# A change to a kernel

A Trainium2 kernel in raw Bass. Each change is traced through the code before it is run; then its result is given, and at the end why.

## The inputs

From the reference program:

~~~python
D_MODEL = 1024
BATCH = 1
SEQ = 1024
DEPTH = 1
DEC_BATCH = 8
DEC_SEQ = 8
PAST_LEN = 4096
PAGE_SIZE = 128
N_MEM = 256
D_CONV = 512
CONV_WIDTH = 31
N_HEADS = 8
HEAD_DIM = 64
D_ATT = N_HEADS * HEAD_DIM
N_IDX_HEADS = 8
IDX_DIM = 64
TOPK_MAX = 256
MEM_HEADS = 4
MEM_HEAD_DIM = 128
D_MEM = MEM_HEADS * MEM_HEAD_DIM
N_BRANCH = 3
D_FF = -(-8 * D_MODEL // (3 * 256)) * 256
Q_BLOCK = 128
EPS = 1e-6
NEG = -1e30
SPLITS = [2 * D_CONV, D_ATT, D_ATT, D_ATT, N_IDX_HEADS * IDX_DIM, IDX_DIM, N_IDX_HEADS, D_MEM, N_BRANCH * D_MODEL]
D_IN = sum(SPLITS)
kernel_name = 'hybrid_conv_dsa_mem_decoder_step'
_gather_rows = jax.vmap(lambda a, i: a[i])
_drawn_inputs = setup_inputs
def setup_inputs(seed: int = 0) -> dict:
    key = jax.random.key(seed)
    ks = jax.random.split(key, 32)
    f32 = jnp.float32
    n_pages = PAST_LEN // PAGE_SIZE
    n_used = DEC_BATCH * n_pages
    n_phys = n_used + max(1, n_used // 4)
    def nrm(k, shape, scale=1.0):
        return jax.random.normal(k, shape, f32) * scale
    def gain(k, shape):
        return 1.0 + 0.05 * jax.random.normal(k, shape, f32)
    page_table = jax.random.permutation(ks[0], n_phys)[:n_used].reshape(DEC_BATCH, n_pages).astype(jnp.int32)
    return {
        'x_prompt': nrm(ks[1], (BATCH, SEQ, D_MODEL)),
        'x_sample': nrm(ks[2], (DEC_BATCH, DEC_SEQ, D_MODEL)),
        'mem_prompt': nrm(ks[3], (BATCH, N_MEM, D_MODEL)),
        'cache_conv': nrm(ks[4], (DEPTH, DEC_BATCH, CONV_WIDTH - 1, D_CONV), 0.5),
        'cache_k': nrm(ks[5], (DEPTH, n_phys, PAGE_SIZE, N_HEADS, HEAD_DIM)),
        'cache_v': nrm(ks[6], (DEPTH, n_phys, PAGE_SIZE, N_HEADS, HEAD_DIM)),
        'cache_idx_k': nrm(ks[7], (DEPTH, n_phys, PAGE_SIZE, IDX_DIM)),
        'cache_mem_k': nrm(ks[8], (DEPTH, DEC_BATCH, N_MEM, MEM_HEADS, MEM_HEAD_DIM)),
        'cache_mem_v': nrm(ks[9], (DEPTH, DEC_BATCH, N_MEM, MEM_HEADS, MEM_HEAD_DIM)),
        'page_table': page_table,
        'g_mix': gain(ks[10], (DEPTH, D_MODEL)),
        'w_in': nrm(ks[11], (DEPTH, D_MODEL, D_IN), D_MODEL ** -0.5),
        'w_conv_dw': nrm(ks[12], (DEPTH, CONV_WIDTH, D_CONV), CONV_WIDTH ** -0.5),
        'b_conv_dw': nrm(ks[13], (DEPTH, D_CONV), 0.02),
        'g_conv_ln': gain(ks[14], (DEPTH, D_CONV)),
        'b_conv_ln': nrm(ks[15], (DEPTH, D_CONV), 0.02),
        'w_conv_out': nrm(ks[16], (DEPTH, D_CONV, D_MODEL), D_CONV ** -0.5),
        'w_att_out': nrm(ks[17], (DEPTH, D_ATT, D_MODEL), D_ATT ** -0.5),
        'g_mem': gain(ks[18], (DEPTH, D_MODEL)),
        'w_mem_kv': nrm(ks[19], (DEPTH, D_MODEL, 2 * D_MEM), D_MODEL ** -0.5),
        'w_mem_out': nrm(ks[20], (DEPTH, D_MEM, D_MODEL), D_MEM ** -0.5),
        'w_out': nrm(ks[21], (DEPTH, D_MODEL, D_MODEL), D_MODEL ** -0.5),
        'g_ffn': gain(ks[22], (DEPTH, D_MODEL)),
        'w_ffn_in': nrm(ks[23], (DEPTH, D_MODEL, 2 * D_FF), D_MODEL ** -0.5),
        'w_ffn_out': nrm(ks[24], (DEPTH, D_FF, D_MODEL), D_FF ** -0.5),
        'g_final': gain(ks[25], (D_MODEL,)),
    }
def setup_inputs(seed=0):
    import zlib
    import numpy as np
    out = dict(_drawn_inputs(seed))
    spreads = {}
    factors = {'b_conv_dw': 4.23, 'g_conv_ln': 2.88, 'b_conv_ln': 7.965}
    for name, (base, spread) in spreads.items():
        noise = np.random.default_rng([zlib.crc32(name.encode()), seed]).standard_normal(out[name].shape)
        drawn = base * np.exp(spread * noise) if base else spread * noise
        out[name] = __import__('jax').numpy.asarray(drawn.astype(out[name].dtype))
    for name, factor in factors.items():
        out[name] = (out[name] * factor).astype(out[name].dtype)
    return out
~~~

## The kernel

This version passes the check below. Parts that the changes do not touch are left out, as marked.

~~~python
from contextlib import ExitStack, contextmanager
import concourse.bass as bass
from concourse import mybir
F32 = mybir.dt.float32
F32R = mybir.dt.float32r
BF16 = mybir.dt.bfloat16
I32 = mybir.dt.int32
ALU = mybir.AluOpType
ACT = mybir.ActivationFunctionType
AX = mybir.AxisListType.X
P = 128
D = 1024
KD = D // P
NB3 = 3
SEQ = 1024
NSEQ, TDEC = 8, 8
NS = NSEQ * TDEC
NT = SEQ + NS
QB = SEQ // P
# ... lines 20 to 24 left out
HEADS, HD = 8, 64
DA = HEADS * HD
IDXD = 64
MH, MD = 4, 128
# ... lines 29 to 36 left out
NEG = -1e30
# ... lines 38 to 41 left out
Z_Q, Z_K, Z_QI, Z_C = 0, 4, 8, 12
# ... lines 43 to 69 left out
        self.eng, self.sem, self.n = eng, sem, 0
# ... lines 71 to 75 left out
    def __init__(self, m, name, src, dst, gain, chunks, spans, sq, rstd, banks, src_ready=None):
        self.m, self.src, self.dst, self.gain, self.chunks, self.spans = m, src, dst, gain, chunks, spans
        self.sq, self.rstd, self.banks, self.src_ready = sq, rstd, banks, src_ready
# ... lines 79 to 154 left out
class SplitGemm:
    def __init__(self, m, ctx, name, segments, kc):
        self.m, self.segments = m, segments
        def sb(n, dt):
            return ctx.enter_context(m.nc.sbuf_tensor(name + n, [P, 2, kc, P], dt))
# ... lines 160 to 251 left out
def stage_constants(nc, m):
# ... lines 253 to 255 left out
    with nc.Block() as block:
        @block.sync
        def _(sp):
            for t, (a, w) in enumerate(TOKEN_TILES):
                src = m.x_prompt[a:a + w, :] if a < SEQ else m.x_sample[:, :]
# ... lines 261 to 298 left out
def stage_inputs(nc, m):
    with ExitStack() as ctx:
# ... lines 301 to 307 left out
        with nc.Block() as block:
# ... lines 309 to 328 left out
            def evac(eng, copy, g, done):
                for t, (a, w) in enumerate(tiles):
                    eng.wait_ge(turned, 2 * t + g + 1)
                    bank = m.B[(2 * t + g) % 4][:, :].rearrange("p (k n) -> p k n", k=4)[:, :, 0:w]
                    copy(xT[:, 4 * g:4 * g + 4, a:a + w], bank).then_inc(done, 1)
# ... lines 334 to 345 left out
def project(nc, m, name, slab_of, n_iter, dst_chunk, per=4, spans=SPANS, src=None, dst=None):
    src = m.hT if src is None else src
    dst = m.z if dst is None else dst
# ... lines 349 to 353 left out
    with ExitStack() as ctx:
        ring = ctx.enter_context(nc.sbuf_tensor(name + "_ring", [P, per, KD, 2 * P], F32))
        with nc.Block() as block:
# ... lines 357 to 381 left out
            def evac(eng, copy, half):
                eng.sem_inc(empty[half], 1)
                with rounds(eng, 0, n_iter) as i:
                    for s in range(per):
                        for n, (a, w) in enumerate(spans):
                            eng.wait_ge(full[half], i * (per * ns) + (s * ns + n + 1))
# ... lines 388 to 390 left out
                eng.wait_ge(empty[half], n_iter * per * ns + 1)
# ... lines 392 to 397 left out
def stage_memory_kv(nc, m, mkvT, mkv):
    with ExitStack() as ctx:
        memx = ctx.enter_context(nc.sbuf_tensor("memx", [P, 2, D], F32))
        memT = ctx.enter_context(nc.sbuf_tensor("memT", [P, KD, NMEM], F32))
# ... lines 402 to 432 left out
        project(nc, m, "memkv", lambda q: wcols(m.w_mem_kv, q * 256, 256), 2, 0, per=2, spans=[(0, NMEM)],
                src=memT, dst=mkvT)
# ... lines 435 to 454 left out
def stage_memory_attention(nc, m, mkvT, mkv):
# ... lines 456 to 458 left out
    with ExitStack() as ctx:
        ck = ctx.enter_context(nc.sbuf_tensor("memc_k", [P, 2, 2, 512], F32))
        cv = ctx.enter_context(nc.sbuf_tensor("memc_v", [P, 2, 2, 512], F32))
        ckT = ctx.enter_context(nc.sbuf_tensor("memc_kT", [P, 4, NMEM], F32))
        prob = ctx.enter_context(nc.sbuf_tensor("mem_prob", [P, 2, MH, NMEM], F32))
        pT = ctx.enter_context(nc.sbuf_tensor("mem_probT", [P, MH, 2, P], F32))
        top = ctx.enter_context(nc.sbuf_tensor("mem_top", [P, 2, 4], F32))
        total = ctx.enter_context(nc.sbuf_tensor("mem_total", [P, 2, 4], F32))
# ... lines 467 to 471 left out
        with nc.Block() as block:
# ... lines 473 to 526 left out
            def _(dve):
                link = Link(dve, s_ch)
                def negmax(i):
                    a, w, s = tiles[i]
                    if s is not None:
                        dve.wait_ge(s_kT, s + 1)
                        for g in range(2):
                            cp = nc.vector.tensor_copy(ckT[:, 2 * g:2 * g + 2, :],
                                                       m.B[4 + g][:, :].rearrange("p (h n) -> p h n", h=2))
                        cp.then_inc(s_kTe, 1)
# ... lines 537 to 544 left out
                    nc.vector.tensor_scalar(top[0:w, i % 2, :], top[0:w, i % 2, :], -scale, None,
                                            ALU.mult).then_inc(s_neg, 1)
# ... lines 547 to 581 left out
def stage_conv(nc, m):
    UL = CW - 1
    with ExitStack() as ctx:
        u = ctx.enter_context(nc.sbuf_tensor("u_prompt", [P, KC, UL + SEQ], F32))
        us = ctx.enter_context(nc.sbuf_tensor("u_sample", [P, KC, NSEQ, UL + TDEC], F32))
# ... lines 587 to 589 left out
        s_zero = m.sem("u_zeroed")
# ... lines 591 to 593 left out
        with ExitStack() as ring_ctx:
# ... lines 595 to 599 left out
            with nc.Block() as block:
                @block.sync
                def _(sp):
# ... lines 603 to 612 left out
                    sp.dma_start(m.o_cs[:, 0:UL - TDEC, :], m.cache_conv[:, TDEC:UL, :]).then_inc(stored, 16)
                    sp.wait_ge(s_te, 5)
                    for s in range(NSEQ):
                        sp.dma_start(m.o_cs[s, UL - TDEC:UL, :], utok[s * TDEC:(s + 1) * TDEC, 1, :]).then_inc(stored, 16)
                    sp.dma_start(m.o_cp[:, :], utok[P - UL:P, 0, :]).then_inc(stored, 16)
                    sp.wait_ge(stored, 16 * (NSEQ + 2))
# ... lines 619 to 661 left out
                def _(dve):
                    nc.vector.memset(u[:, :, 0:UL], 0.0).then_inc(s_zero, 1)
# ... lines 664 to 666 left out
                    for g in range(2):
                        dve.wait_ge(s_t, g + 2)
                        for c in range(KC):
                            cp = nc.vector.tensor_copy(us[:, c, 4 * g:4 * g + 4, 0:UL],
                                                       m.B[7 - g][:, c * HR:(c + 1) * HR]
                                                       .rearrange("p (s r) -> p s r", s=4))
                        cp.then_inc(s_te, 1)
# ... lines 674 to 687 left out
                    for n in range(2):
                        dve.wait_ge(s_t, n + 4)
                        rows = P if n == 0 else NS
                        nc.vector.tensor_copy(utok[0:rows, n, :], m.B[6 + n][0:rows, :]).then_inc(s_te, 1)
                    dve.wait_ge(s_te, 5)
                    dve.wait_ge(s_zero, 1)
# ... lines 694 to 706 left out
        with nc.Block() as block:
# ... lines 708 to 720 left out
            def _(dve):
                for k in range(CW):
                    for c in range(KC):
                        if k >= 1:
                            dve.wait_ge(tap, 2 * ((k - 1) * KC + c + 1))
                        for dst, src in ((acc[:, c, 0:SEQ], u[:, c, k:k + SEQ]),
                                         (acc[:, c, SEQ:NT].rearrange("p (s t) -> p s t", s=NSEQ),
                                          us[:, c, :, k:k + TDEC])):
                            if k == 0:
                                nc.vector.tensor_scalar(dst, src, wdw[:, c, 0:1], m.bdw_sb[:, c:c + 1],
                                                        ALU.mult, ALU.add).then_inc(tap, 1)
                            else:
                                nc.vector.scalar_tensor_tensor(out=dst, in0=src, scalar=wdw[:, c, k:k + 1], in1=dst,
                                                               op0=ALU.mult, op1=ALU.add).then_inc(tap, 1)
# ... lines 735 to 784 left out
def stage_rows(nc, m):
    ntile = QB + 1
    tiles = [(t * P, P) for t in range(QB)] + [(SEQ, NS)]
    with ExitStack() as ctx:
# ... lines 789 to 795 left out
        with nc.Block() as block:
            @block.sync
            def _(sp):
                for a in (0, IDXD):
                    sp.dma_start(w[:, :, a:a + IDXD], wcols(m.w_in, O_KI, IDXD)).then_inc(w_in, 16)
                sp.dma_start(w[:, :, 2 * IDXD:], wcols(m.w_in, O_WI, HEADS)).then_inc(w_in, 16)
                sp.dma_start(m.branch_spill[:, S_C:S_C + KC, :], m.z[:, Z_C:Z_C + KC, :]).then_inc(stored, 16)
                for t, (a, n) in enumerate(tiles):
                    sp.wait_ge(s_kte, t + 1)
                    dst = m.o_kp[a:a + n, :] if a < SEQ else m.o_ks[:, :]
                    sp.dma_start(dst, krow[0:n, t % 2, :]).then_inc(k_out[t % 2], 16)
                    sp.wait_ge(s_kwe, t + 1)
                    dst = m.o_ip[a:a + n, :] if a < SEQ else m.o_is[:, :]
                    sp.dma_start(dst, m.kiw[0:n, t, 0:IDXD]).then_inc(stored, 16)
# ... lines 810 to 834 left out
            def _(act):
                for n, (a, cw) in enumerate(SPANS):
                    act.wait_ge(s_ki, n + 1)
                    nc.scalar.copy(m.kiT[:, a:a + cw], m.B[n][:, 0:cw]).then_inc(s_kie, 1)
                for t, (a, n) in enumerate(tiles):
# ... lines 840 to 842 left out
                    nc.scalar.copy(krow[0:n, t % 2, :], m.B[3 + t % 2][0:n, :]).then_inc(s_kte, 1)
                act.wait_ge(s_kie, 3)
            @block.vector
            def _(dve):
                for t, (a, n) in enumerate(tiles):
                    dve.wait_ge(s_kw, t + 1)
                    nc.vector.tensor_copy(m.kiw[0:n, t, :], m.B[7][0:n, 0:IDXD + HEADS]).then_inc(s_kwe, 1)
# ... lines 850 to 855 left out
MOFF = [P * b * (b + 1) // 2 for b in range(QB + 1)]
# ... lines 857 to 860 left out
NPAIR = NSEQ // 2
# ... lines 862 to 865 left out
def stage_prompt_scores(nc, m):
    def sl(b):
        return prompt_scores(m, b)
    with ExitStack() as c1:
        steps = [(b, h) for b in range(FB, QB) for h in range(HEADS)]
        s_dots, s_relu, s_acc, s_split = m.sem("pidx_dots"), m.sem("pidx_relu"), m.sem("pidx_acc"), m.sem("h_split")
        with nc.Block() as block:
# ... lines 873 to 904 left out
            def _(dve):
                for n, (b, h) in enumerate(steps):
# ... lines 907 to 909 left out
                    if h == 0:
                        nc.vector.tensor_scalar(sl(b), relu[:, n % 2, 0:L], w, None, ALU.mult).then_inc(s_acc, 1)
                    else:
                        dve.wait_ge(s_acc, n)
                        nc.vector.scalar_tensor_tensor(out=sl(b), in0=relu[:, n % 2, 0:L], scalar=w, in1=sl(b),
                                                       op0=ALU.mult, op1=ALU.add).then_inc(s_acc, 1)
# ... lines 916 to 920 left out
def stage_select(nc, m, sscore):
    def sl(b):
        return prompt_scores(m, b)
    with ExitStack() as ctx:
# ... lines 925 to 931 left out
        with nc.Block() as block:
# ... lines 933 to 956 left out
            def _(act):
                def evac_values(r, s, r0):
# ... lines 959 to 967 left out
                    act.dma_start(m.o_vp.rearrange("(t p) n -> p t n", p=P)[:, 4 * s:4 * s + 4, bass.ds(r * (2 * P), 2 * P)],
                                  gate[:, s, 0:SEQ].rearrange("p (t n) -> p t n", n=2 * P)).then_inc(gate_out[s], 16)
# ... lines 970 to 981 left out
                act.dma_start(m.o_vs[:, :], m.vsamp[:, :]).then_inc(vs_out, 16)
# ... lines 983 to 986 left out
            def _(dve):
                link = Link(dve, s_set)
                for b in range(FB):
                    if b:
                        nc.vector.memset(m.mask[:, MOFF[b]:MOFF[b] + P * b], 0.0)
                    cp = nc.vector.tensor_copy(m.mask[:, MOFF[b] + P * b:MOFF[b + 1]], m.trib[:, :])
# ... lines 993 to 1053 left out
def stage_prompt_attend(nc, m):
# ... lines 1055 to 1057 left out
    with ExitStack() as ctx:
        prob = ctx.enter_context(nc.sbuf_tensor("att_prob", [P, 3, SEQ], F32))
        pT = ctx.enter_context(nc.sbuf_tensor("att_probT", [P, 2, QB, P], F32))
        top = ctx.enter_context(nc.sbuf_tensor("att_top", [P, 2], F32))
        negtop = ctx.enter_context(nc.sbuf_tensor("att_negtop", [P, 2], F32))
        total = ctx.enter_context(nc.sbuf_tensor("att_total", [P, 2, HEADS], F32))
        outn = ctx.enter_context(nc.sbuf_tensor("att_out", [P, DA], F32))
# ... lines 1065 to 1068 left out
        s_pv, s_inv, s_on = m.sem("att_pv"), m.sem("att_inv"), m.sem("att_normed")
        s_ot, s_oe = m.sem("att_out_turned"), m.sem("att_out_placed")
        high = [sum(1 for (b, _) in steps[:n] if b >= 4) for n in range(ns + 1)]
        with nc.Block() as block:
# ... lines 1073 to 1078 left out
            def _(pe):
# ... lines 1080 to 1116 left out
                def turn_out(b):
                    pe.wait_ge(s_on, b + 1)
# ... lines 1119 to 1121 left out
                    mm.then_inc(s_ot, 1)
# ... lines 1123 to 1132 left out
            def _(dve):
# ... lines 1134 to 1153 left out
                def finish(b):
                    dve.wait_ge(s_pv, 8 * (b + 1))
                    nc.vector.reciprocal(total[:, b % 2, :], total[:, b % 2, :]).then_inc(s_inv, 1)
                    dve.wait_ge(s_inv, b + 1)
                    if b >= 1:
                        dve.wait_ge(s_ot, b)
                    nc.vector.tensor_tensor(outn[:, :].rearrange("p (h d) -> p h d", h=HEADS),
                                            m.B[6 + b % 2][:, :].rearrange("p (h d) -> p h d", h=HEADS),
                                            total[:, b % 2, :].unsqueeze(2).to_broadcast([P, HEADS, HD]),
                                            ALU.mult).then_inc(s_on, 1)
                    dve.wait_ge(s_ot, b + 1)
# ... lines 1165 to 1175 left out
            def _(act):
# ... lines 1177 to 1184 left out
                for n in range(ns + 2):
                    if n >= 2:
                        low_half(n - 2)
                    if n < ns:
# ... lines 1189 to 1192 left out
                        if h == 0 and b >= 2:
                            act.wait_ge(s_on, b - 1)
                        base = 1024 * (n % 2)
                        nc.scalar.activation(prob[:, n % 3, 0:P * (b + 1)], m.BB[:, base:base + P * (b + 1)], ACT.Exp,
                                             bias=negtop[:, n % 2:n % 2 + 1], scale=scale,
                                             accum_out=total[:, b % 2, h:h + 1]).then_inc(s_exp, 1)
PPC = 4
NC2 = NPAGE // (2 * PPC)
def stage_sample_setup(nc, m):
    s_set, s_tr = m.sem("samp_setup"), m.sem("samp_spread_turned")
    with nc.Block() as block:
        @block.vector
        def _(dve):
            link = Link(dve, s_set)
            link(nc.vector.memset(m.q_idx[:, :, :], 0.0))
            for par in range(2):
                for h in range(HEADS):
                    o = (h % 2) * 64
                    src = m.z[o:o + 64, Z_QI + h // 2, SEQ:NT].rearrange("p (i a t) -> p i a t", a=2, t=TDEC)
                    nc.vector.tensor_copy(m.q_idx[par * 64:par * 64 + 64, :, par * 64 + h * TDEC:
                                                  par * 64 + (h + 1) * TDEC], src[:, :, par, :])
            spread = m.ident[0:64, 0:64].rearrange("p (g t) -> p g t", t=TDEC).unsqueeze(2).to_broadcast([64, 8, HEADS, TDEC])
            link(nc.vector.tensor_copy(m.spreadf[0:64, :].rearrange("p (g h t) -> p g h t", h=HEADS, t=TDEC), spread))
            dve.wait_ge(s_tr, 1)
            link(nc.vector.tensor_tensor(m.wpick[:, :, :], m.B[1][:, 0:NPAIR * HEADS].rearrange("p (i h) -> p i h", h=HEADS),
                                         m.headmask[:, :].unsqueeze(1).to_broadcast([P, NPAIR, HEADS]), ALU.mult))
            link(nc.vector.tensor_reduce(m.wcol[:, :], m.wpick[:, :, :], AX, ALU.add))
            for i in range(NPAIR):
                w = nc.vector.tensor_scalar(m.w_sel[:, i, :], m.B[0][:, i * 64:(i + 1) * 64], m.wcol[:, i:i + 1], None,
                                            ALU.mult)
            link(w)
        @block.tensor
        def _(pe):
            pe.wait_ge(s_set, 2)
            for i in range(NPAIR):
                mm = nc.tensor.transpose(m.B[0][:, i * 64:(i + 1) * 64], m.spreadf[0:64, i * P:(i + 1) * P],
                                         m.ident[0:64, 0:64])
                mm = nc.tensor.matmul(m.B[1][:, i * HEADS:(i + 1) * HEADS], m.spreadf[0:64, i * P:(i + 1) * P],
                                      m.kiw[0:NS, QB, IDXD:], start=True, stop=True)
            mm.then_inc(s_tr, 1)
def stage_sample_operands(nc, m):
    s_set = m.sem("samp_operands")
    with nc.Block() as block:
        @block.vector
        def _(dve):
# ... lines 1238 to 1251 stand in the diff
        NSL = 4
        page = ctx.enter_context(nc.sbuf_tensor("ik_page", [P, NSL, PPC, 2, IDXD], F32))
        kT = ctx.enter_context(nc.sbuf_tensor("ik_T", [P, 2, 512], F32))
        relu = ctx.enter_context(nc.sbuf_tensor("ik_relu", [P, 2, 512], F32))
        page_in = [[m.sem(f"ik_page_in_{e}{i}") for i in range(NSL)] for e in ("sync", "gpsimd", "scalar")]
        s_free, s_kev = m.sem("ik_page_free"), m.sem("ik_T_ready")
        s_dots, s_relu, s_ws = m.sem("ik_dots"), m.sem("ik_relu_s"), m.sem("ik_wsum")
        s_hev = [m.sem(f"ik_half_evac{i}") for i in range(2)]
        s_end = m.sem("ik_end")
        NQ = 2 * NPAIR
        with nc.Block() as block:
            def load_page(eng, arrived, r, q, g, par):
                hf, i = q // NPAIR, q % NPAIR
                at = r * PPC + ((2 * i + par) * NPAGE + hf * NC2 * PPC + g)
                phys = eng.value_load(m.pages[0:1, bass.ds(at, 1)], min_val=0, max_val=NPHYS - 1)
                eng.dma_start(page[:, q % NSL, g, par, :].rearrange("p (a d) -> p a d", a=1),
                              m.cache_idx_k[bass.ds(phys, 1)].rearrange("a p d -> p a d")).then_inc(arrived[q % NSL], 16)
            def load_pages(eng, par):
                with eng.Fori(0, NC2) as r:
                    for q in range(NQ):
                        eng.wait_ge(s_free, r * NQ + (q + 1))
# ... lines 1273 to 1281 left out
            def _(pe):
# ... lines 1283 to 1296 left out
                def wsum(r, q):
                    hf, i = q // NPAIR, q % NPAIR
                    pe.wait_ge(s_relu, r * NQ + (q + 3))
                    if i == 0:
                        pe.wait_ge(s_hev[hf], r + 1)
# ... lines 1302 to 1314 left out
                for i in range(NPAIR):
# ... lines 1316 to 1319 left out
                    nc.tensor.matmul(m.B[5][64:128, 0:NS], m.w_sel[:, i, :], relu[:, i % 2, 0:NS],
                                     start=(i == 0), stop=(i == NPAIR - 1)).then_inc(s_ws, 1)
# ... lines 1322 to 1343 left out
            def _(dve):
                nc.vector.memset(score[0:64, HALF:SW], NEG).then_inc(s_end, 1)
                for s, free in ((s_free, NSL), (s_kev, 2), (s_dots, 2), (s_relu, 2), (s_ws, 2), (s_hev[0], 1), (s_hev[1], 1)):
                    dve.sem_inc(s, free)
                with dve.Fori(0, NC2) as r:
                    for q in range(NQ):
# ... lines 1350 to 1352 left out
                        if q in (NPAIR + 1, NQ - 1):
                            hf = int(q == NQ - 1)
                            dve.wait_ge(s_ws, r * NQ + (NPAIR * hf + NPAIR + 2))
                            nc.vector.tensor_copy(score[hf * 64:hf * 64 + 64, bass.ds(r * 512, 512)],
                                                  m.B[4 + hf][hf * 64:hf * 64 + 64, :]).then_inc(s_hev[hf], 1)
                dve.wait_ge(s_ws, NC2 * NQ + NPAIR + 2)
                nc.vector.tensor_tensor(score[64:128, HALF:SW], m.B[5][64:128, 0:NS], m.newmask[64:128, :], ALU.add
                                        ).then_inc(s_end, 1)
                dve.wait_ge(s_end, 2)
def stage_sample_attend(nc, m):
    scale = HD ** -0.5
    NCH = 2 * NC2
# ... lines 1365 to 1376 stand in the diff
        k_in = [m.sem(f"k_page_in{i}") for i in range(NKP)]
        v_in = [m.sem(f"v_page_in{i}") for i in range(NVP)]
# ... lines 1379 to 1390 stand in the diff
            def load_values(eng, i, par):
                with eng.Fori(0, NCH) as r:
                    for k in range(PPC):
                        g = 2 * k + par
                        eng.wait_ge(s_vfree, r * NVP + (i * NCH * NVP + g + 1))
                        phys = eng.value_load(m.pages[0:1, bass.ds(r * PPC + ((2 * i + par) * NPAGE + k), 1)],
                                              min_val=0, max_val=NPHYS - 1)
                        eng.dma_start(vp[:, g, :].rearrange("p (a d) -> p a d", a=1),
# ... lines 1399 to 1401 left out
            def _(sp):
                sp.dma_start(m.z_back[:, :, :], m.branch_spill[:, :, :]).then_inc(branches_in, 16)
                for i in range(NPAIR):
                    with sp.Fori(0, NC2) as r:
                        for g in range(NG):
                            hf, par, pg = g // 8, g // 4 % 2, g % 4
                            sp.wait_ge(s_kfree, r * NG + (i * NC2 * NG + g + 1))
                            phys = page_number(sp, r, i, par, hf, pg)
# ... lines 1410 to 1419 left out
            def _(pe):
                def turn(r, i, gr):
                    for pg in range(4):
# ... lines 1423 to 1426 left out
                        for j in range(4):
                            mm = nc.tensor.transpose(m.B[pg][:, j * P:(j + 1) * P], kp[:, g % NKP, j * P:(j + 1) * P],
                                                     m.ident[:, :])
                        mm.then_inc(s_kfree, 1)
                def qk(r, i, gr):
                    hf, par = gr // 2, gr % 2
                    if par == 0:
                        pe.wait_ge(s_sev, r * 2 + (i * (NCH + 1) + hf + 1))
                        nc.tensor.matmul(m.B[4 + hf][:, :], m.spreadb[:, hf, i * P:(i + 1) * P],
                                         m.smask[:, bass.ds(r * 512, 512)], start=True, stop=False,
                                         skip_group_check=True)
# ... lines 1438 to 1445 stand in the diff
                        for gr in range(5):
                            if gr < 4:
                                turn(r, i, gr)
                            if gr >= 1:
                                qk(r, i, gr - 1)
                    pe.wait_ge(s_sev, (i + 1) * (NCH + 1))
                    nc.tensor.matmul(m.B[4][:, 0:NS], m.spreadb[:, 1, i * P:(i + 1) * P], m.smask[:, HALF:SW],
# ... lines 1453 to 1460 stand in the diff
                    for e in s_kev:
                        pe.wait_ge(e, (i + 1) * NC2 * NG // 2 + 2)
# ... lines 1463 to 1469 stand in the diff
                                                         m.ident[:, :])
                        else:
                            mm = nc.tensor.transpose(m.B[c % 2][0:NS, 0:P], S[c][:, 0:NS], m.ident[:, :])
# ... lines 1473 to 1495 stand in the diff
                            turn_p(c)
                        if c >= 1:
                            pv(c - 1)
# ... lines 1499 to 1507 stand in the diff
                for pg in (odd, 2 + odd):
                    g = gr * 4 + pg
                    eng.wait_ge(s_kfree, r * NG + (i * NC2 * NG + g + 1 + NKP))
                    copy(KT[par][:, :, pg * P:(pg + 1) * P], m.B[pg][:, :].rearrange("p (j n) -> p j n", j=4)
                         ).then_inc(s_kev[odd], 1)
            @block.scalar
            def _(act):
                for i in range(NPAIR):
                    if i:
                        act.wait_ge(s_pt, i * (NCH + 1))
                        act.wait_ge(s_pv, i)
                    with act.Fori(0, NC2) as r:
                        for gr in range(5):
                            if gr < 4:
                                key_evac(act, nc.scalar.copy, r, i, gr, 0)
                            if gr in (2, 4):
                                hf = gr // 2 - 1
                                act.wait_ge(s_qk, r * 4 + (i * NC2 * 4 + 2 * hf + 4))
                                nc.scalar.copy(m.z[:, bass.ds(r + (Z_K + hf * NC2), 1), 0:512],
                                               m.B[4 + hf][:, :].rearrange("p (a n) -> p a n", a=1)).then_inc(s_sev, 1)
                    act.wait_ge(s_chunk, i + 1)
                    nc.scalar.copy(S[NCH][:, 0:NS], m.B[4][:, 0:NS]).then_inc(s_sev, 1)
                    act.wait_ge(s_neg, i + 1)
                    act.wait_ge(s_sev, (i + 1) * (NCH + 1) + 2)
# ... lines 1532 to 1550 stand in the diff
                            if gr < 4:
                                key_evac(dve, nc.vector.tensor_copy, r, i, gr, 1)
                            if gr in (2, 4):
                                hf = gr // 2 - 1
                                dve.wait_ge(s_sev, r * 2 + (i * (NCH + 1) + hf + 3))
                                nc.vector.tensor_reduce(top[:, bass.ds(r + hf * NC2, 1)],
                                                        m.z[:, bass.ds(r + (Z_K + hf * NC2), 1), 0:512], AX, ALU.max
                                                        ).then_inc(s_max, 1)
                    dve.wait_ge(s_sev, (i + 1) * (NCH + 1) + 2)
                    nc.vector.tensor_reduce(top[:, NCH:NCH + 1], S[NCH][:, 0:NS], AX, ALU.max).then_inc(s_max, 1)
                    dve.wait_ge(s_max, (i + 1) * (NCH + 1) + 2)
                    if i:
                        dve.wait_ge(s_exp, i)
# ... lines 1564 to 1579 stand in the diff
    branches = ((m.w_conv_out, m.z_back[:, S_C:S_C + KC, :]), (m.w_att_out, m.z[:, Z_Q:Z_Q + 4, :]),
                (m.w_mem_out, m.z_back[:, S_OM:S_OM + MH, :]))
    U = 2 * NB3
    NR = KD // 2
    with ExitStack() as ctx:
        ring = ctx.enter_context(nc.sbuf_tensor("merge_ring", [P, U, 4, P], F32))
        gate = ctx.enter_context(nc.sbuf_tensor("merge_gate", [P, 2, NT], F32))
        total = ctx.enter_context(nc.sbuf_tensor("merge_total", [P, 1, NT], F32))
# ... lines 1588 to 1593 left out
        with nc.Block() as block:
# ... lines 1595 to 1609 left out
            def _(pe):
                with pe.Fori(0, NR) as r:
                    for s in range(U):
                        src = branches[s % NB3][1]
# ... lines 1614 to 1621 left out
            def _(dve):
                for sem, free in ((s_full, 3 * U), (s_prod, 6), (s_sum, 2), (s_lo, 1)):
                    dve.sem_inc(sem, free)
                with dve.Fori(0, NR) as r:
                    for s in range(U):
# ... lines 1627 to 1629 left out
                        for n, (a, w) in enumerate(SPANS):
                            dve.wait_ge(s_full, r * (3 * U) + (3 * s + n + 1 + 3 * U))
                            g = gate[:, s % 2, a:a + w]
                            nc.vector.tensor_tensor(total[:, 0, a:a + w] if s % NB3 == 0 else g,
                                                    m.B[3 * (s % 2) + n][:, 0:w], g, ALU.mult).then_inc(s_prod, 1)
# ... lines 1635 to 1640 left out
            def _(act):
                with act.Fori(0, NR) as r:
                    for j in range(2):
                        act.wait_ge(s_sum, r * 4 + (2 * j + 4))
                        nc.scalar.copy(m.a_hi[:, bass.ds(r * 2 + j, 1), :], total[:, :, :]).then_inc(s_hi, 1)
# ... lines 1646 to 1754 left out
def stage_output(nc, m):
    tiles = [(t * P, P) for t in range(QB)] + [(SEQ, NS)]
    with ExitStack() as ctx:
# ... lines 1758 to 1763 left out
        with nc.Block() as block:
# ... lines 1765 to 1776 left out
            def evac(eng, copy, g):
                for t, (a, w) in enumerate(tiles):
                    eng.wait_ge(turned, 2 * t + g + 1)
                    if t >= 3:
                        eng.wait_ge(stored[t % 3], 16 * (t // 3))
                    copy(y[0:w, t % 3, g * 512:(g + 1) * 512], m.B[2 * (t % 2) + g][0:w, :]).then_inc(ev[g], 1)
# ... lines 1783 to 1791 left out
            def _(sp):
                for t, (a, w) in enumerate(tiles):
                    for e in ev:
                        sp.wait_ge(e, t + 1)
                    dst = m.o_yp[a:a + w, :] if a < SEQ else m.o_ys[:, :]
                    sp.dma_start(dst, y[0:w, t % 3, :]).then_inc(stored[t % 3], 16)
                for i in range(3):
                    sp.wait_ge(stored[i], 16 * 3)
def build(nc, io):
    with ExitStack() as ctx:
        m = Memory(nc, io)
        in_phase = []
        def sem(name):
            in_phase.append(nc.alloc_semaphore(name))
            return in_phase[-1]
# ... lines 1807 to 1811 left out
        m.sem = sem
        def sb(name, shape, dt=F32, c=ctx, side="left"):
            return c.enter_context(nc.sbuf_tensor(name, shape, dt, side=side))
        m.BB = ctx.enter_context(nc.psum_tensor("banks", [P, 8 * 512], F32))
        m.B = [m.BB[:, b * 512:(b + 1) * 512] for b in range(8)]
        m.ident, m.ones, m.tri = sb("ident", [P, P]), sb("ones", [P, P]), sb("tri", [P, P])
# ... lines 1818 to 1830 left out
        m.vsamp = sb("vsamp", [NS, DA], c=c_ki)
# ... lines 1832 to 1849 left out
        with ExitStack() as c:
            m.a_hi = sb("h_hi", [P, KD, NT], F32R, c=c, side="right")
            m.a_lo = sb("h_lo", [P, KD, NT], F32R, c=c, side="right")
# ... lines 1853 to 1855 left out
            with ExitStack() as c2:
                m.q_idx = sb("q_idx", [P, NPAIR, P], c=c2)
                m.spreadf = sb("spreadf", [P, NPAIR * P], c=c2)
                m.w_sel = sb("w_sel", [P, NPAIR, NS], c=c2)
                stage_sample_setup(nc, m)
                stage_sample_score(nc, m, sscore)
            end_phase()
            m.smask = sb("smask", [P, SW], BF16, c=c_mask)
            c_pmask = c_mask.enter_context(ExitStack())
            m.mask = sb("mask", [P, MOFF[QB]], BF16, c=c_pmask)
            stage_select(nc, m, sscore)
        stage_prompt_attend(nc, m)
        c_pmask.close()
# ... lines 1869 to 1875 stand in the diff
            stage_sample_attend(nc, m)
        end_phase()
        c_mask.close()
        c_ki.close()
        m.a_hi, m.a_lo = sb("a_hi", [P, KD, NT], F32R), sb("a_lo", [P, KD, NT], F32R)
        stage_merge(nc, m)
        c_z.close()
        m.x2 = sb("x2", [P, KD, NT])
# ... lines 1884 to 1887 left out
def kernel(**inputs):
# ... lines 1889 to 1892 left out
    shapes = {
        "x_prompt": (SEQ, D), "x_sample": (NS, D), "mem_prompt": (NMEM, D), "cache_conv": (NSEQ, CW - 1, DC),
        "cache_k": (NPHYS, PAGE, DA), "cache_v": (NPHYS, PAGE, DA), "cache_idx_k": (NPHYS, PAGE, IDXD),
# ... lines 1896 to 1922 left out
~~~

## The check

Each version is built for the chip and then run in the instruction-level simulator with its race detector on. The run must end, and the outputs must be finite and agree with the reference within bounds. A version can fail by a data race, a semaphore race, a deadlock, NaN or inf, wrong values, a read of memory that it has not written, or a refusal by the build. The simulator fills memory that was never written with NaN and refuses most reads of bytes that still belong to an earlier tile. The race detector takes semaphore waits and drains, with what follows from them, as order. Queue order serves between TensorE's matmuls and transposes, except in the row-tile case below; on another engine it does not order a compute instruction's write after an earlier compute instruction's read, whatever the distance. It also counts as data races, when nothing orders them, two engines on one PSUM bank and 32-partition quadrant, reads included; two matmuls from different row tiles of one tiling mode into one bank and quadrant; and two Pool instructions in which different Q7 cores both read or both write the same 16 partitions, the cores being counted from each operand's start partition. A wait on an engine's compute instruction covers its earlier compute instructions. Most reads of SBUF or PSUM bytes last written under another tensor's name are refused, padding included.

## Change 1, to the kernel above

~~~diff
--- before.py
+++ after.py
@@ -1238,14 +1238,23 @@
             link = Link(dve, s_set)
             nc.vector.memset(m.spreadb[:, :, :], 0.0)
             link(nc.vector.memset(m.q_bd[:, :, :, :], 0.0))
-            for h in range(HEADS):
-                o = (h % 2) * 64
-                src = m.z[o:o + 64, Z_Q + h // 2, SEQ:NT].rearrange("p (s t) -> p s t", t=TDEC)
-                nc.vector.tensor_copy(m.q_bd[o:o + 64, :, h // 2, h * TDEC:(h + 1) * TDEC], src)
+            for odd in range(2):
+                o = odd * 64
+                for par in range(2):
+                    col = par * 2 * TDEC + odd * TDEC
+                    src = m.z[o:o + 64, Z_Q:Z_Q + 4, SEQ:NT].rearrange("p j (i a t) -> p j i a t", a=2, t=TDEC)
+                    dst = m.q_bd[:, :, :, :].rearrange("p (i a) j n -> p j i a n", a=2)
+                    for j in range(4):
+                        nc.vector.tensor_copy(dst[o:o + 64, j, :, par, col:col + TDEC], src[:, j, :, par, :])
             for a in (0, 64):
-                spread = m.ident[a:a + 64, a:a + 64].rearrange("p (g t) -> p g t", t=TDEC).unsqueeze(2)
-                w = nc.vector.tensor_scalar(m.spreadb[a:a + 64, a // 64, :].rearrange("p (g h t) -> p g h t", h=HEADS, t=TDEC),
-                                            spread.to_broadcast([64, 8, HEADS, TDEC]), -NEG, None, ALU.mult)
+                spread = m.ident[a:a + 64, a:a + 64].rearrange("p (i a t) -> p i a t", a=2, t=TDEC)
+                rows = m.spreadb[a:a + 64, a // 64, :].rearrange("p (i j n) -> p i j n", j=4, n=4 * TDEC)
+                for par in range(2):
+                    for odd in range(2):
+                        col = par * 2 * TDEC + odd * TDEC
+                        w = nc.vector.tensor_scalar(rows[:, :, :, col:col + TDEC],
+                                                    spread[:, :, par, :].unsqueeze(2).to_broadcast([64, NPAIR, 4, TDEC]),
+                                                    -NEG, None, ALU.mult)
             link(w)
 def stage_sample_score(nc, m, score):
     with ExitStack() as ctx:
@@ -1365,12 +1374,12 @@
     S = [m.z[:, Z_K + c, 0:512] for c in range(NCH + 1)]
     SS = m.z[:, Z_K:Z_K + NCH, 0:512]
     KT = [m.z[:, Z_K + 4 * par:Z_K + 4 * par + 4, 512:SEQ] for par in range(2)]
-    PT = [m.z[:, Z_K + 9, 512:SEQ], m.z[:, Z_K + 10, 512:SEQ]]
     NKP, NVP = 16, 8
     with ExitStack() as ctx:
         vp = ctx.enter_context(nc.sbuf_tensor("v_page", [P, NVP, DA], F32))
         kp = ctx.enter_context(nc.sbuf_tensor("k_page", [P, NKP, DA], F32))
-        outn = ctx.enter_context(nc.sbuf_tensor("satt_out", [P, DA], F32))
+        pT = ctx.enter_context(nc.sbuf_tensor("satt_probT", [P, 2, 2, 4 * P], F32))
+        outn = ctx.enter_context(nc.sbuf_tensor("satt_out", [P, P], F32))
         top = ctx.enter_context(nc.sbuf_tensor("satt_top", [P, NCH + 1], F32))
         negtop = ctx.enter_context(nc.sbuf_tensor("satt_negtop", [P, 2], F32))
         total = ctx.enter_context(nc.sbuf_tensor("satt_total", [P, 2], F32))
@@ -1379,12 +1388,15 @@
         s_kfree, s_kev = m.sem("k_page_turned"), [m.sem("kT_evac_act"), m.sem("kT_evac_dve")]
         s_qk, s_chunk = m.sem("satt_qk"), m.sem("satt_chunk")
         s_sev, s_max, s_neg, s_exp = m.sem("satt_s_evac"), m.sem("satt_max"), m.sem("satt_neg"), m.sem("satt_exp")
-        s_pt, s_pte = m.sem("satt_pT"), m.sem("satt_pT_evac")
+        s_pt, s_pte = m.sem("satt_pT"), [m.sem("satt_pT_even"), m.sem("satt_pT_odd")]
+        s_zero = m.sem("satt_pT_zeroed")
         s_vfree, s_pv = m.sem("v_page_used"), m.sem("satt_pv")
         s_on, s_ot, s_oe, s_ch = m.sem("satt_normed"), m.sem("satt_out_turned"), m.sem("satt_placed"), m.sem("satt_chain")
         NG = 16
         branches_in = m.sem("branches_back")
         with nc.Block() as block:
+            def turned_before(i, c):
+                return i * (5 - c % 2) + c // 2
             def page_number(eng, r, i, par, hf, g):
                 at = r * PPC + ((2 * i + par) * NPAGE + hf * NC2 * PPC + g)
                 return eng.value_load(m.pages[0:1, bass.ds(at, 1)], min_val=0, max_val=NPHYS - 1)
@@ -1438,8 +1450,8 @@
                     for e in s_kev:
                         pe.wait_ge(e, r * (NG // 2) + (i * NC2 * NG // 2 + gr * 2 + 4))
                     for j in range(4):
-                        mm = nc.tensor.matmul(m.B[4 + hf][par * 64:par * 64 + 64, :], m.q_bd[:, 2 * i + par, j, :],
-                                              KT[par][:, j, :], start=False, stop=(j == 3), skip_group_check=True)
+                        mm = nc.tensor.matmul(m.B[4 + hf][32 * j:32 * j + 32, :], m.q_bd[:, 2 * i + par, j, :],
+                                              KT[par][:, j, :], start=False, stop=True, skip_group_check=True)
                     mm.then_inc(s_qk, 1)
                 for i in range(NPAIR):
                     with pe.Fori(0, NC2) as r:
@@ -1453,8 +1465,8 @@
                                      start=True, stop=False, skip_group_check=True)
                     for par in range(2):
                         for j in range(4):
-                            mm = nc.tensor.matmul(m.B[4][par * 64:par * 64 + 64, 0:NS], m.q_bd[:, 2 * i + par, j, :],
-                                                  m.z[:, Z_K + j, SEQ:NT], start=False, stop=(j == 3),
+                            mm = nc.tensor.matmul(m.B[4][32 * j:32 * j + 32, 0:NS], m.q_bd[:, 2 * i + par, j, :],
+                                                  m.z[:, Z_K + j, SEQ:NT], start=False, stop=True,
                                                   skip_group_check=True)
                     mm.then_inc(s_chunk, 1)
                     pe.wait_ge(s_exp, i + 1)
@@ -1463,7 +1475,7 @@
                     def turn_p(c):
                         n = i * (NCH + 1) + c
                         if c >= 2:
-                            pe.wait_ge(s_pte, n - 1)
+                            pe.wait_ge(s_pte[c % 2], turned_before(i, c))
                         if c < NCH:
                             for k in range(4):
                                 mm = nc.tensor.transpose(m.B[c % 2][:, k * P:(k + 1) * P], S[c][:, k * P:(k + 1) * P],
@@ -1473,23 +1485,27 @@
                         mm.then_inc(s_pt, 1)
                     def pv(c):
                         n = i * (NCH + 1) + c
-                        pe.wait_ge(s_pte, n + 1)
+                        pe.wait_ge(s_pte[c % 2], turned_before(i, c) + 1)
                         if c == 0 and i:
                             pe.wait_ge(s_on, i)
                         if c < NCH:
                             for k in range(4):
                                 for par in range(2):
                                     pe.wait_ge(v_in[k * 2 + par], 16 * (i * NCH + c + 1))
-                                    mm = nc.tensor.matmul(m.B[6][par * 64:par * 64 + 64, :],
-                                                          PT[c % 2][:, k * P + par * 64:k * P + par * 64 + 64],
-                                                          vp[:, k * 2 + par, :], start=(c == 0 and k == 0), stop=False,
-                                                          skip_group_check=True)
+                                    for j in range(4):
+                                        mm = nc.tensor.matmul(m.B[6][32 * j:32 * j + 32, 0:P],
+                                                              pT[:, c % 2, par, k * P + 32 * j:k * P + 32 * j + 32],
+                                                              vp[:, k * 2 + par, j * P:(j + 1) * P],
+                                                              start=(c == 0 and k == 0 and par == 0), stop=False,
+                                                              skip_group_check=True)
                                     mm.then_inc(s_vfree, 1)
                         else:
                             for par in range(2):
-                                mm = nc.tensor.matmul(m.B[6][par * 64:par * 64 + 64, :],
-                                                      PT[c % 2][0:NS, par * 64:par * 64 + 64], m.vsamp[0:NS, :],
-                                                      start=False, stop=True, skip_group_check=True)
+                                for j in range(4):
+                                    mm = nc.tensor.matmul(m.B[6][32 * j:32 * j + 32, 0:P],
+                                                          pT[0:NS, c % 2, par, 32 * j:32 * j + 32],
+                                                          m.vsamp[0:NS, j * P:(j + 1) * P], start=False,
+                                                          stop=(par == 1), skip_group_check=True)
                             mm.then_inc(s_pv, 1)
                     for c in range(NCH + 2):
                         if c <= NCH:
@@ -1499,9 +1515,19 @@
                     pe.wait_ge(s_on, i + 1)
                     if i:
                         pe.wait_ge(s_oe, i)
-                    for j in range(4):
-                        mm = nc.tensor.transpose(m.B[7][:, j * P:(j + 1) * P], outn[:, j * P:(j + 1) * P], m.ident[:, :])
-                    mm.then_inc(s_ot, 1)
+                    nc.tensor.transpose(m.B[7][:, 0:P], outn[:, :], m.ident[:, :]).then_inc(s_ot, 1)
+            def prob_evac(eng, copy, i, c0):
+                for c in range(c0, NCH + 1, 2):
+                    n = i * (NCH + 1) + c
+                    eng.wait_ge(s_pt, n + 1)
+                    if c >= 2:
+                        eng.wait_ge(s_vfree, (i * NCH + c) * NVP)
+                    rows, blocks = (P, 16) if c < NCH else (NS, 4)
+                    for par in range(2):
+                        cols = slice(par * 2 * TDEC, (par + 1) * 2 * TDEC)
+                        cp = copy(pT[0:rows, c % 2, par, 0:blocks * 32].rearrange("p (b n) -> p b n", n=32)[:, :, cols],
+                                  m.B[c % 2][0:rows, 0:blocks * 32].rearrange("p (b n) -> p b n", n=32)[:, :, cols])
+                    cp.then_inc(s_pte[c % 2], 1)
             def key_evac(eng, copy, r, i, gr, odd):
                 par = gr % 2
                 eng.wait_ge(s_qk, r * 4 + (i * NC2 * 4 + gr + 1))
@@ -1532,19 +1558,17 @@
                     nc.scalar.activation(SS, SS, ACT.Exp, bias=negtop[:, 0:1], scale=scale, accum_out=total[:, 0:1])
                     nc.scalar.activation(S[NCH][:, 0:NS], S[NCH][:, 0:NS], ACT.Exp, bias=negtop[:, 0:1], scale=scale,
                                          accum_out=total[:, 1:2]).then_inc(s_exp, 1)
-                    for c in range(0, NCH + 1):
-                        n = i * (NCH + 1) + c
-                        act.wait_ge(s_pt, n + 1)
-                        if c >= 2 and c - 2 < NCH:
-                            act.wait_ge(s_vfree, (i * NCH + c) * NVP)
-                        rows, cols = (P, 512) if c < NCH else (NS, P)
-                        nc.scalar.copy(PT[c % 2][0:rows, 0:cols], m.B[c % 2][0:rows, 0:cols]).then_inc(s_pte, 1)
+                    if i == 0:
+                        act.wait_ge(s_zero, 1)
+                    prob_evac(act, nc.scalar.copy, i, 0)
             @block.vector
             def _(dve):
                 link = Link(dve, s_ch)
                 for s, free in ((s_kfree, NKP), (s_vfree, NVP), (s_kev[0], 2), (s_kev[1], 2), (s_qk, 2), (s_sev, 2),
                                 (s_max, 2)):
                     dve.sem_inc(s, free)
+                nc.vector.memset(pT[:, :, :, :], 0.0).then_inc(s_zero, 1)
+                dve.wait_ge(s_zero, 1)
                 for i in range(NPAIR):
                     with dve.Fori(0, NC2) as r:
                         for gr in range(5):
@@ -1564,16 +1588,17 @@
                     link(nc.vector.tensor_reduce(negtop[:, 1:2], top[:, :], AX, ALU.max))
                     nc.vector.tensor_scalar(negtop[:, 0:1], negtop[:, 1:2], -scale, None, ALU.mult).then_inc(s_neg, 1)
                     dve.wait_ge(s_exp, i + 1)
+                    prob_evac(dve, nc.vector.tensor_copy, i, 1)
                     dve.wait_ge(s_pv, i + 1)
                     link(nc.vector.tensor_tensor(total[:, 0:1], total[:, 0:1], total[:, 1:2], ALU.add))
                     link(nc.vector.reciprocal(total[:, 0:1], total[:, 0:1]))
-                    nc.vector.tensor_scalar(outn[:, :], m.B[6][:, :], total[:, 0:1], None, ALU.mult).then_inc(s_on, 1)
+                    nc.vector.tensor_scalar(outn[:, :], m.B[6][:, 0:P], total[:, 0:1], None, ALU.mult).then_inc(s_on, 1)
                     dve.wait_ge(s_ot, i + 1)
-                    for h in range(HEADS):
-                        o, j = (h % 2) * 64, h // 2
-                        src = m.B[7][o:o + 64, j * P:(j + 1) * P].rearrange("p (a h t) -> p a h t", a=2, t=TDEC)
-                        dst = m.z[o:o + 64, Z_Q + j, SEQ + 2 * i * TDEC:SEQ + 2 * (i + 1) * TDEC]
-                        cp = nc.vector.tensor_copy(dst.rearrange("p (a t) -> p a t", a=2), src[:, :, h, :])
+                    for odd in range(2):
+                        o = odd * 64
+                        src = m.B[7][o:o + 64, 0:P].rearrange("p (j a h t) -> p j a h t", a=2, h=2, t=TDEC)
+                        dst = m.z[o:o + 64, Z_Q:Z_Q + 4, SEQ + 2 * i * TDEC:SEQ + 2 * (i + 1) * TDEC]
+                        cp = nc.vector.tensor_copy(dst.rearrange("p j (a t) -> p j a t", a=2), src[:, :, :, odd, :])
                     cp.then_inc(s_oe, 1)
                 dve.wait_ge(s_oe, NPAIR)
 def stage_merge(nc, m):
@@ -1869,7 +1894,7 @@
         end_phase()
         with ExitStack() as c:
             m.spreadb = sb("spreadb", [P, 2, NPAIR * P], BF16, c=c)
-            m.q_bd = sb("q_bd", [P, NSEQ, 4, NS], c=c)
+            m.q_bd = sb("q_bd", [P, NSEQ, 4, 4 * TDEC], c=c)
             stage_sample_operands(nc, m)
             c_back = c_z.enter_context(ExitStack())
             m.z_back = sb("z_back", [P, 8, NT], c=c_back, side="right")
~~~

### Trace

1. Hunks in order.
- Operands: `q_bd` goes from 64 to 32 columns per (sequence, j). `spreadb` columns become i*128 + 32j + 16par + 8odd + t.
- Attend buffers: `PT` in `m.z` is replaced by `pT` [P,2,2,512] F32. `outn` shrinks to [P,P].
- Semaphores: `s_pte` becomes a pair, `s_zero` is new, `turned_before` is new.
- QK (chunks and tail): outputs go to rows 32j..32j+32 of B[4+hf] and B[4], with `stop=True`.
- `turn_p`/`pv`: per-parity waits; four 32-row matmuls into B[6][.., 0:P].
- Output turn: one transpose into B[7][:, 0:P].
- `prob_evac`: Activation takes even c, Vector takes odd c. Vector memsets `pT`.
- Final placement: two copies into `m.z` Z_Q.
- Build: the `q_bd` shape.

2. `q_bd` contents. Are head and sequence placed correctly? `dst[o:o + 64, j, :, par, col:col + TDEC]` is q_bd[o.., 2i+par, j, 16par+8odd+t], shape [64,4,8]. `src[:, j, :, par, :]` is chunk Z_Q+j, token (2i+par)*8+t, also [64,4,8]. Head 2j+odd sits on partitions 64·odd of chunk j, as it did before with h//2 and h%2. For j=3, par=1, odd=1 the column is 24..31, inside 32. Everything else is zero from the memset, whose `link` wait precedes the copies and covers the earlier `spreadb` memset as well.

3. `spreadb`. Rows are "p (i j n)" with j=4, n=32, so 512 columns give i=4. Output [64,4,4,8] meets the broadcast [64,4,4,8]. For i=0, par=1, odd=0, j=2 the columns are 64+16..23, and the source is ident columns 8..15, which is token 8+t of sequence 1. That is the row QK gives to sequence 1, head 4. Over par and odd all 32 columns of each block are written. The final `link(w)` covers all eight instructions.

4. QK accumulation. The par==0 call issues the mask matmul over all 128 partitions with `start=True`, setting all four quadrants of the bank. Then j=0..3 add rows 32j with `start=False`. At par==1 the same rows get a second add, with columns 0..15 of the stationary zero, so the par 0 rows gain 0·K, with K finite. Does `stop=True` on par 0 end the group early? The Trainium skill (PSUM) states that last_mm behaves like flag 0x0, so the par 1 matmul still accumulates. `skip_group_check=True` is on each.

5. Are four 32-row outputs in one bank a conflict? They are column tiles 0, 32, 64, 96 with the full 128-row contraction, so there is a single row tile; the skill's TensorE page names 0/32/64/96 as legal column positions. Activation reads the bank only after `s_qk` reaches r*4+...+2hf+4: two initial plus both parities of that half. `mm.then_inc(s_qk, 1)` still fires once per group on the last j. The tail writes B[4] the same way, on j 0..3 for both parities, and `s_chunk` fires after all of it.

6. `pT` bytes. Who writes the columns that no evacuation writes? `nc.vector.memset(pT[:, :, :, :], 0.0).then_inc(s_zero, 1)` writes all of it under its own name. Vector waits on `s_zero` itself before slot 1; Activation waits at i == 0 before slot 0. PE reads only after `s_pte`, hence after the memset. Par 0 always writes block columns 0:16 and par 1 always 16:32, so the other halves stay zero.

7. `turned_before`. Even c per pair: 0,2,4,6,8, five. Odd: four. For i=0, c=2: 1, the evacuation of c=0. c=3: 1, that of c=1. For i=1, c=8: 5+4=9, where c=6 of pair 1 is the ninth even increment. For i=3, c=7: 12+3=15, where c=5 is number 15. `pv` adds one, giving the evacuation of c itself. Each semaphore has one incrementing engine, so no wait can be met by the other engine's count.

8. Reuse of `pT`. At c≥2 the wait is `s_vfree` ≥ (8i+c)*8. Eight initial plus eight per finished chunk: after pv(c-2) of pair i the value is 8+(8i+c-1)*8, equal. The increment sits after the j loop, so it stays one per (k, par), 8 per chunk, and covers the four reads. For c=0 of pair i>0, Activation's `act.wait_ge(s_pv, i)` covers pv(8), slot 0's last reader. For c=1, Vector passed `dve.wait_ge(s_pv, i + 1)` in the previous trip.

9. Banks 0 and 1. turn_p(0) and turn_p(1) have no `s_pte` wait. The last readers are the key evacuations, closed by the wait over both `s_kev`. Prior-pair probability reads were waited for by pv(7) and pv(8). Activation touches bank 0 and Vector bank 1 during `prob_evac`, so no shared bank.

10. Deadlock question, with Vector now inside the chain. PE order: turn 0, turn 1, pv 0, turn 2, pv 1, turn 3, pv 2. Vector c=1 needs `s_pt` ≥ 2, given before pv 0. c=3 needs `s_pt` ≥ 4 and `s_vfree` ≥ 24, which pv 0 and pv 1 supply; turn 3 needs `s_pte[1]` ≥ 1, from c=1. c=7 needs 56 = 8+6·8, through pv 5, issued before turn 7. Activation c=8 needs 64, through pv 6, also before turn 8. pv(0) of a later pair waits `s_on` ≥ i, incremented by Vector in the preceding pair. No cycle appears.

11. PV values. Stationary `pT[:, c%2, par, k*P+32j: +32]` keeps S rows 32j..; moving `vp[.., j*P:(j+1)*P]` holds heads 2j, 2j+1. First matmul per j has `start` at c=0,k=0,par=0 in its own quadrant; par 1 adds. The skill (PSUM) holds first_mm clearing to the quadrants written, so j=1 does not clear j=0. At c=8, 64 rows and 4 blocks, matching `pT[0:NS...]`.

12. Output. Row 32j+16a+8h+t after the transpose is column "(j a h t)". Partitions 64·odd.. hold head 2j+odd's dimensions, and `src[:, :, :, odd, :]` is [64,4,2,8], as is dst. `total` and `outn` share row order. B[7] is reused after `s_oe`, B[6] after `s_on`, `outn` after `s_ot`.

13. Space: `pT` +8192, `outn` −1536, `q_bd` −4096, net +2560 bytes per partition. The total cannot be formed from printed lines; merge, with two 34,816-byte operands plus rings beside z, looks heavier than this stage. Semaphores grow by two.

14. No fault was found. The riskiest new access is Vector's write into `pT` slot 1 beside PE's reads, closed by `eng.wait_ge(s_vfree, (i * NCH + c) * NVP)` and, across pairs, `dve.wait_ge(s_pv, i + 1)`. A residual doubt is how the builder takes a 32-row output at partition 96. The forecast is a pass.

Verdict before the run: it passes the check (chance of passing: 83 in 100).

### Result

The version passed the check. It also gave the right result on a Trainium2 chip.

## Why change 1 passed

A near version failed with a data race:

~~~text
PsumBankConflict: PSUM bank conflict (core 0): Activation READ(banks) and the earlier DVE READ(banks) both use PSUM bank 0, partitions 0-31, and nothing orders them: the earlier instruction is DVE instruction #1430 and engine Activation is only synchronized with DVE instructions through #1429.
Prior Instruction I-13711 : DVE TensorCopy wait:S[satt_pT]>=1 out=[dt.float32@satt_probT_set+528:[[2048, 128], [32, 16], [1, 16]]] in=[dt.float32@banks_set+16:[[4096, 128], [32, 16], [1, 16]]]  update:S[satt_pT_odd]++1
[cut]
~~~

From that version to this one (the hunks that bear on the fault; 3 others are left out):

~~~diff
--- before.py
+++ after.py
@@ -1517,6 +1517,6 @@
                         pe.wait_ge(s_oe, i)
                     nc.tensor.transpose(m.B[7][:, 0:P], outn[:, :], m.ident[:, :]).then_inc(s_ot, 1)
-            def prob_evac(eng, copy, i, par):
-                for c in range(NCH + 1):
+            def prob_evac(eng, copy, i, c0):
+                for c in range(c0, NCH + 1, 2):
                     n = i * (NCH + 1) + c
                     eng.wait_ge(s_pt, n + 1)
@@ -1524,8 +1524,9 @@
                         eng.wait_ge(s_vfree, (i * NCH + c) * NVP)
                     rows, blocks = (P, 16) if c < NCH else (NS, 4)
-                    cols = slice(par * 2 * TDEC, (par + 1) * 2 * TDEC)
-                    copy(pT[0:rows, c % 2, par, 0:blocks * 32].rearrange("p (b n) -> p b n", n=32)[:, :, cols],
-                         m.B[c % 2][0:rows, 0:blocks * 32].rearrange("p (b n) -> p b n", n=32)[:, :, cols]
-                         ).then_inc(s_pte[par], 1)
+                    for par in range(2):
+                        cols = slice(par * 2 * TDEC, (par + 1) * 2 * TDEC)
+                        cp = copy(pT[0:rows, c % 2, par, 0:blocks * 32].rearrange("p (b n) -> p b n", n=32)[:, :, cols],
+                                  m.B[c % 2][0:rows, 0:blocks * 32].rearrange("p (b n) -> p b n", n=32)[:, :, cols])
+                    cp.then_inc(s_pte[c % 2], 1)
             def key_evac(eng, copy, r, i, gr, odd):
                 par = gr % 2
~~~

The easiest break is two engines reading one PSUM bank while the turned probabilities are evacuated. `for c in range(c0, NCH + 1, 2):` keeps that from happening: Activation calls `prob_evac` with 0 and reads `m.B[c % 2]` only as bank 0, Vector calls it with 1 and reads only bank 1. One engine copies both `par` halves of its chunk, and `cp.then_inc(s_pte[c % 2], 1)` marks that chunk done.

In the near version `for c in range(NCH + 1):` ran on each engine and the split was by `par`, so both read bank `c % 2` after the same `s_pt` value. The message's DVE TensorCopy waits for `satt_pT` >= 1, reads `banks` from element 16 in blocks of 32, and increments `satt_pT_odd`: that is c = 0, par 1, bank 0. The Activation read's id is not printed; it is likely the c = 0, par 0 copy. Disjoint columns do not help, since the quadrant is the same.

The rule is in the message ("both use PSUM bank 0, partitions 0-31, and nothing orders them"), and the Trainium skill (PSUM) agrees: ScalarE and VectorE reads of one bank and quadrant at once collide, with wrong data and status 1004. The near version on a chip: not run. The changed version gave the right result there.

The trace in hindsight. The forecast was right. Step 9 decided it: "Activation touches bank 0 and Vector bank 1 during `prob_evac`, so no shared bank", which is exactly what the near version lacked. Step 14 ranks the write into `pT` slot 1 as riskiest, while the near run shows the shared bank read as the place that broke; its closing lines do hold. The doubt about a 32-row output at partition 96 is settled by the pass and the chip result. Step 13 could not form the space total and guessed that merge is heavier; the build fitting settles only that this version fits.

To carry over. When a PSUM evacuation is shared between ScalarE and VectorE and nothing orders the two engines' reads, check that the split is by bank or by 32-partition quadrant: two such reads of disjoint columns in one bank and quadrant still collide.
